# A change to a kernel

A Trainium2 kernel in Tile for eight cores. Each change is traced through the code before it is run; then its result is given, and at the end why.

## The inputs

From the reference program:

~~~python
D_MODEL = 2048
BATCH = 1
SEQ = 256
DEPTH = 2
N_A_LAYERS = DEPTH // 2
N_B_LAYERS = DEPTH - N_A_LAYERS
EPS = 1e-6
GLA_HEADS = 4
GLA_KEY_DIM = D_MODEL // 2
GLA_VAL_DIM = D_MODEL
GLA_HEAD_K = GLA_KEY_DIM // GLA_HEADS
GLA_HEAD_V = GLA_VAL_DIM // GLA_HEADS
GLA_GATE_RANK = 16
GLA_GATE_NORMALIZER = 16.0
GLA_CHUNK = 64
MOBA_HEADS = 16
MOBA_HEAD_DIM = D_MODEL // MOBA_HEADS
MOBA_BLOCK = 256
MOBA_TOPK = 3
MOBA_Q_CHUNK = 32
REL_BUCKETS = 32
REL_MAX_DISTANCE = 128
FFN_HIDDEN = ((8 * D_MODEL // 3 + 255) // 256) * 256
CONV_WIDTH = 3
kernel_name = "yoco_gla_moba_convffn_t5bias"
_drawn_inputs = setup_float32
def setup_float32(seed: int = 0) -> dict:
    key = jax.random.key(0)
    ks = jax.random.split(key, 21)
    f32 = jnp.float32
    def nrm(k, shape, scale):
        return jax.random.normal(k, shape, f32) * scale
    def gain(k, shape):
        return 1.0 + 0.02 * jax.random.normal(k, shape, f32)
    D, KD, VD, R = D_MODEL, GLA_KEY_DIM, GLA_VAL_DIM, GLA_GATE_RANK
    HD = MOBA_HEADS * MOBA_HEAD_DIM
    F = FFN_HIDDEN
    return {
        "x": nrm(ks[0], (BATCH, SEQ, D), 1.0),
        "gla_norm": gain(ks[1], (N_A_LAYERS, D)),
        "gla_w_in": nrm(ks[2], (N_A_LAYERS, D, 2 * KD + 2 * VD), D ** -0.5),
        "gla_gk_w1": nrm(ks[3], (N_A_LAYERS, D, R), D ** -0.5),
        "gla_gk_w2": nrm(ks[4], (N_A_LAYERS, R, KD), R ** -0.5),
        "gla_gk_b": nrm(ks[5], (N_A_LAYERS, KD), 0.1),
        "gla_o_norm": gain(ks[6], (N_A_LAYERS, GLA_HEAD_V)),
        "gla_w_out": nrm(ks[7], (N_A_LAYERS, VD, D), VD ** -0.5),
        "kv_norm": gain(ks[8], (D,)),
        "kv_w": nrm(ks[9], (D, 2 * HD), D ** -0.5),
        "k_norm_w": gain(ks[10], (MOBA_HEAD_DIM,)),
        "moba_norm": gain(ks[11], (N_B_LAYERS, D)),
        "moba_w_q": nrm(ks[12], (N_B_LAYERS, D, HD), D ** -0.5),
        "moba_q_norm": gain(ks[13], (N_B_LAYERS, MOBA_HEAD_DIM)),
        "moba_w_out": nrm(ks[14], (N_B_LAYERS, HD, D), HD ** -0.5),
        "rel_bias": nrm(ks[15], (REL_BUCKETS, MOBA_HEADS), 0.2),
        "ffn_norm": gain(ks[16], (DEPTH, D)),
        "ffn_w_up": nrm(ks[17], (DEPTH, D, 2 * F), D ** -0.5),
        "ffn_conv_w": nrm(ks[18], (DEPTH, CONV_WIDTH, 2 * F), CONV_WIDTH ** -0.5),
        "ffn_conv_b": nrm(ks[19], (DEPTH, 2 * F), 0.02),
        "ffn_w_down": nrm(ks[20], (DEPTH, F, D), F ** -0.5),
    }
def setup_float32(seed=0):
    import zlib
    import numpy as np
    out = dict(_drawn_inputs(seed))
    spreads = {}
    factors = {'gla_o_norm': 4.389,
     'kv_norm': 8.0,
     'k_norm_w': 8.0,
     'moba_norm': 8.0,
     'moba_q_norm': 8.0,
     'ffn_norm': 3.051,
     'ffn_conv_b': 3.02,
     'rel_bias': 3.101}
    for name, (base, spread) in spreads.items():
        noise = np.random.default_rng([zlib.crc32(name.encode()), seed]).standard_normal(out[name].shape)
        drawn = base * np.exp(spread * noise) if base else spread * noise
        out[name] = __import__('jax').numpy.asarray(drawn.astype(out[name].dtype))
    for name, factor in factors.items():
        out[name] = (out[name] * factor).astype(out[name].dtype)
    return out
def setup_inputs():
    return {k: jnp.asarray(v).astype(jnp.bfloat16) for k, v in setup_float32(0).items()}
~~~

## The kernel

This version passes the check below. Parts that the changes do not touch are left out, as marked.

~~~python
import math
import ml_dtypes
import numpy as np
import concourse.bass as bass
from concourse import mybir
ACT = mybir.ActivationFunctionType
ALU = mybir.AluOpType
AX = mybir.AxisListType
BF = mybir.dt.bfloat16
F32 = mybir.dt.float32
HF = mybir.dt.float16
G8 = [list(range(8))]
C8 = ("core_a", "core_b", "hbm")
EPS = 1e-6
H = 128
FH = 704
def input_shard_spec():
    return {
        "gla_gk_w2": (None, None, ("core_a", "core_b")),
        "gla_gk_b": (None, ("core_a", "core_b")),
        "gla_o_norm": (None, "hbm"),
        "gla_w_out": (None, None, C8),
# ... lines 23 to 43 left out
def kernel(tc, ins, outs):
    nc = tc.nc
    out = outs[0]
    mm = nc.tensor.matmul
    V, S, P = nc.vector, nc.scalar, nc.gpsimd
# ... lines 49 to 54 left out
    with ExitStack() as st:
        cst = st.enter_context(tc.sbuf_pool(name="cst", bufs=1))
        wp = st.enter_context(tc.sbuf_pool(name="wp", bufs=1))
        wk = st.enter_context(tc.sbuf_pool(name="wk", bufs=2))
        rcv = st.enter_context(tc.sbuf_pool(name="rcv", bufs=1))
        ps = st.enter_context(tc.psum_pool(name="ps", bufs=1))
        drp = st.enter_context(tc.tile_pool(name="drp", bufs=1, space=bass.MemoryType.DRAM))
        st.enter_context(tc.manual_schedule())
        oall = [rcv.tile([128, 8, 2, H], HF, name=f"oall{i}") for i in range(2)]
        hall = [rcv.tile([128, 8, 2, H], HF, name=f"hall{i}") for i in range(2)]
        o5 = [rcv.tile([128, 8, 2, H], HF, name=f"o5{i}") for i in range(2)]
        hid1 = [rcv.tile([128, 8, 3, H], HF, name=f"hid1{i}") for i in range(2)]
        hid2 = [rcv.tile([128, 8, 3, H], HF, name=f"hid2{i}") for i in range(2)]
        fin = [o5[i][:].bitcast(BF).rearrange("p c m t -> p c (m t)") for i in range(2)]
        dnr = [hid1[i][:].rearrange("p c j t -> p (c j t)")[:, 0:2048].rearrange("p (c f) -> p c f", c=8) for i in range(2)]
        dns = [hid2[i][:].rearrange("p c j t -> p (c j t)")[:, 0:2048].rearrange("p (c f) -> p c f", c=8) for i in range(2)]
        ssr = [rcv.tile([128, 8, 1], F32, name=f"ssr{i}") for i in range(8)]
        idf = cst.tile([128, 128], F32, name="idf")
        P.memset(idf[:], 1.0)
        P.affine_select(out=idf[:], in_=idf[:], pattern=[[1, 128]], compare_op=ALU.is_equal, fill=0.0, base=0, channel_multiplier=-1)
        idb = cst.tile([128, 128], BF, name="idb")
        V.tensor_copy(idb[:], idf[:])
        idh = cst.tile([128, 128], HF, name="idh")
        V.tensor_copy(idh[:], idf[:])
        x = ins["x"]
        xb = wp.tile([128, 5, 2048], BF, name="xb", tag="wd")
        xt = [xb[:, i, :] for i in range(2)]
        xw = [xb[:, 2 + i, :].bitcast(HF).rearrange("p (j t) -> p j t", j=16) for i in range(2)]
        for i in range(2):
            nc.scalar.dma_start(out=xt[i], in_=x[0, i * H:(i + 1) * H, :])
        pid = nc.sync.partition_id()
        head = nc.sync.snap(pid // 2)
        gnorm = cst.tile([128, 16], BF, name="gnorm")
        nc.scalar.dma_start(out=gnorm[:], in_=ins["gla_norm"][0, :].rearrange("(p j) -> p j", p=128))
        w1 = cst.tile([128, 16, 16], BF, name="w1")
        nc.scalar.dma_start(out=w1[:], in_=ins["gla_gk_w1"][0, :, :].rearrange("(p j) r -> p j r", p=128))
        w2 = cst.tile([17, 256], BF, name="w2")
        nc.scalar.dma_start(out=w2[0:16, :], in_=ins["gla_gk_w2"][0, :, :])
        nc.scalar.dma_start(out=w2[16:17, :], in_=ins["gla_gk_b"][0:1, :])
        warm = cst.tile([1, 1], F32, name="warm")
        V.memset(warm[:], 0.0)
        S.activation(warm[:], warm[:], ACT.Exp)
        shared = [t[:] for t in (*oall, *hall, *o5, *hid1, *hid2, *ssr)]
        cc = st.enter_context(tc.collective(replica_groups=G8, shared_outs=shared, sems=30))
        sems = list(cc.sems)
        def bcast(dst, src, a2a=False):
            s = sems.pop(0)
            if a2a:
                n = cc.remote_dma_broadcast_einops(dst, src, remote_sem=s, rearrange="R p S f -> S p R f")
            else:
                n = cc.remote_dma_broadcast_einops(dst, src, remote_sem=s, repeat="R p f -> S p R f")
            cc.wait_inc(s, n, acquire=[dst])
        def w8(nm):
            return wp.tile([128, 16, 256], BF, name=nm, tag="w8", bufs=5)
        wi = ins["gla_w_in"]
        def load_in(nm, off):
            t = w8(nm)
            nc.sync.dma_start(out=t[:], in_=wi[0, :, bass.ds(off, 256)].rearrange("(p j) c -> p j c", p=128))
            return t
        wv = wp.tile([128, 16, 272], BF, name="wv", tag="up01")
# ... lines 115 to 118 left out
        vec = cst.tile([12, 128], BF, name="vec")
        relb = cst.tile([33, 2], BF, name="relb")
        V.memset(relb[:], 1.0)
        oht = cst.tile([33, 384], BF, name="oht")
        pmask = cst.tile([128, 8], F32, name="pmask")
        nc.sync.dma_start(out=pmask[:], in_=pm_d[bass.ds(pid, 1), :].partition_broadcast(128))
        xs = cst.tile([128, 2, 256], BF, name="xs")
        nc.sync.dma_start(out=xs[:], in_=x[0, :, bass.ds(pid * 256, 256)].rearrange("(i p) c -> p i c", p=128))
        cvw = cst.tile([16, FH], BF, name="cvw")
# ... lines 128 to 131 left out
        def gate(d, g):
            if g is not None:
                tc.add_manual_dep(d.ins, g.ins.name, mybir.DependencyInfo(mybir.DependencyClass.Sync, mybir.DependencyReason.DATA), reason="pace")
        def load_w8(nm, src, g=None):
            t = w8(nm)
            d = nc.sync.dma_start(out=t[:], in_=src.rearrange("(k p) c -> p k c", p=128))
            gate(d, g)
            return t
        CW = (384, 320)
        def up_tiles(L):
            return {(au, ci): wp.tile([128, 16, 384 if (au, ci) != (1, 1) else 320], BF, name=f"up{L}{au}{ci}", tag=f"up{au}{ci}")
                    for ci in range(2) for au in range(2)}
        def up_piece(L, up, n, g=None):
            ci, au, kh = n // 4, (n // 2) % 2, n % 2
            w = CW[ci]
            src = ins["ffn_w_up"][L, kh * 1024:(kh + 1) * 1024, bass.ds(pid * FH + (au * 8 * FH + ci * 384), w)]
            d = nc.sync.dma_start(out=up[au, ci][:, kh * 8:(kh + 1) * 8, 0:w], in_=src.rearrange("(k p) c -> p k c", p=128))
            gate(d, g)
        def load_down(L, g=None):
            if L == 0:
                t = wp.tile([128, 5, 2048], BF, name="wd0", tag="wd")
                th = th0
                wsrc = ins["ffn_w_down"]
                for j in range(5):
                    d = nc.sync.dma_start(out=t[:, j, :], in_=wsrc[0, bass.ds(pid * FH + j * 128, 128), :])
                    gate(d, g)
                nc.sync.dma_start(out=th[64:128, :], in_=wsrc[0, bass.ds(pid * FH + 640, 64), :])
                return t, th
            t = wp.tile([128, 8, 5, 256], BF, name=f"wd{L}", tag="wd")
            th = wp.tile([128, 8, 256], BF, name=f"wdh{L}", tag="wdh")
            cs = bass.ds(pid * 256, 256)
            for c in range(8):
                d = nc.sync.dma_start(out=t[:, c, :, :], in_=ins["ffn_w_down"][L, c * FH:c * FH + 640, cs].rearrange("(j p) n -> p j n", p=128))
                gate(d, g)
            d = nc.sync.dma_start(out=th[64:128, :, :], in_=ins["ffn_w_down"][L, :, cs].rearrange("(c r) n -> r c n", r=FH)[640:704, :, :])
            return t, th
        onf = cst.tile([128, 128], F32, name="onf")
        V.memset(onf[:], 1.0)
        onb = cst.tile([128, 128], BF, name="onb")
        V.memset(onb[:], 1.0)
        nhalf = cst.tile([128, 1], F32, name="nhalf")
        V.memset(nhalf[:], -0.5)
        th0 = wp.tile([128, 2048], BF, name="wdh0", tag="wdh")
        V.memset(th0[0:64, :], 0.0)
        smask = cst.tile([128, 4, 64], F32, name="smask")
# ... lines 177 to 179 left out
        for i in range(2):
            t = cst.tile([17, 128], HF, name=f"tsb{i}")
            V.memset(t[:], 1.0)
            tsb.append(t)
        def mmt(shape, dt=F32, nm="mm"):
            return ps.tile(shape, dt, name=nm, tag="mm", bufs=5)
        def smt(shape, dt=F32, nm="sm"):
            return ps.tile(shape, dt, name=nm, tag="sm", bufs=3)
        def bc2(ap, n):
            return ap.unsqueeze(1).to_broadcast([128, n, ap.shape[-1]])
        def bcast_col(col, nm):
            dg = wk.tile([128, 128], F32, name="dg", tag="dg")
            V.tensor_scalar(dg[:], idf[:], col, None, ALU.mult)
            p = smt([128, 128], nm="bcp")
            mm(p[:], onf[:], dg[:], start=True, stop=True)
            return p
        h = cst.tile([128, 2, 256], F32, name="h")
        rtok = []
        for i in range(2):
            ss = wk.tile([128, 1], F32, name="xss")
            S.activation(xb[:, 4, :], xt[i], ACT.Square, accum_out=ss[:])
            for b in range(2):
                pt = ps.tile([128, 8, 128], BF, name="ptr", tag="mm", bufs=5)
                xv = xt[i].rearrange("t (p j) -> t p j", j=16)
                for j in range(8):
                    nc.tensor.transpose(pt[:, j, :], xv[:, :, b * 8 + j], idb[:])
                V.tensor_tensor(xw[i][:, b * 8:(b + 1) * 8, :], pt[:], gnorm[:, b * 8:(b + 1) * 8].unsqueeze(2).to_broadcast([128, 8, 128]), ALU.mult)
            ms = wk.tile([128, 1], F32, name="xms")
            P.tensor_scalar(ms[:], ss[:], 1.0 / 2048, EPS, ALU.mult, ALU.add)
            rs = cst.tile([128, 1], F32, name=f"xrs{i}")
            P.tensor_tensor(rs[:], ms[:], nhalf[:], ALU.pow)
            rtok.append(rs)
        V.tensor_copy(wv[:, :, 256:272], w1[:])
        for r0, r1, ap in ((0, 2, ins["gla_o_norm"][0, :]), (6, 8, ins["ffn_norm"][0, :]), (2, 4, ins["kv_norm"][:]),
                           (4, 6, ins["moba_norm"][0, :]), (8, 10, ins["ffn_norm"][1, :]), (10, 11, ins["k_norm_w"][:]),
                           (11, 12, ins["moba_q_norm"][0, :])):
            P.dma_start(out=vec[r0:r1, :], in_=ap.rearrange("(m p) -> m p", p=128))
        P.dma_start(out=relb[0:32, :], in_=ins["rel_bias"][:, :])
        P.dma_start(out=oht[:], in_=oh_d[:, :])
        vt = []
        tkt = []
        for i in range(2):
# ... lines 222 to 224 left out
            v = cst.tile([128, 256], HF, name=f"vt{i}", tag=f"gv{i}")
            S.activation(v[:], p[:, 0:256], ACT.Copy, scale=rtok[i][:])
            vt.append(v)
            t = wk.tile([128, 16], HF, name="tkt")
            V.tensor_scalar(t[:], p[:, 256:272], rtok[i][:], None, ALU.mult)
            tkt.append(t)
        for i in range(2):
            pt = smt([16, 128], HF, nm="tps")
            nc.tensor.transpose(pt[:], tkt[i][:], idh[:])
            V.tensor_copy(tsb[i][0:16, :], pt[:])
        def proj_T(w, i, nm, mid=None):
            p = mmt([128, 2, 128], nm=nm)
            for m in range(2):
                for j in range(16):
                    mm(p[:, m, :], w[:, j, m * 128:(m + 1) * 128], xw[i][:, j, :], start=(j == 0), stop=(j == 15))
                if mid is not None and m == 0:
                    mid()
            return p
        gke = []
        pgs = []
        def gk_start():
            for i in range(2):
                pg = smt([128, 2, 128], nm="gkp")
                for m in range(2):
                    mm(pg[:, m, :], w2[:, m * 128:(m + 1) * 128], tsb[i][:], start=True, stop=True)
                e = wk.tile([128, 256], F32, name="gke", tag="s0")
                pgf = pg[:].rearrange("p m t -> p (m t)")
                S.activation(e[:], pgf, ACT.Abs)
                S.activation(e[:], e[:], ACT.Exp, scale=-1.0)
                gke.append(e)
                pgs.append(pgf)
        pqs = [proj_T(wq, 0, "pq", gk_start)]
        rbc = []
        for i in range(2):
            bp = bcast_col(rtok[i][:], "rb")
            rb = cst.tile([128, 128], F32, name=f"rbc{i}", tag=f"gr{i}")
# ... lines 261 to 266 left out
        for i in range(2):
            ls = wk.tile([128, 256], F32, name="gkls", tag="s1")
            V.scalar_tensor_tensor(ls[:], pgs[i], 0.0, gke[i][:], ALU.min, ALU.subtract)
            b = wk.tile([128, 4, 64], F32, name="gkb", tag="s2")
            V.tensor_tensor_scan(b[:].rearrange("p c t -> p (c t)"), smask[:].rearrange("p c t -> p (c t)"), ls[:], 0.0, ALU.mult, ALU.add)
            d = wk.tile([128, 4, 64], F32, name="gkd", tag="s3")
            V.tensor_tensor(d[:], b[:, :, 63:64].to_broadcast([128, 4, 64]), b[:], ALU.subtract)
            eb = wk.tile([128, 2, 128], F32, name=f"eb{i}", tag="s5")
            S.activation(eb[:].rearrange("p m (c t) -> p (m c) t", c=2), b[:], ACT.Exp, scale=1.0 / 16)
            en = wk.tile([128, 2, 128], F32, name=f"en{i}", tag="s6")
            S.activation(en[:].rearrange("p m (c t) -> p (m c) t", c=2), b[:], ACT.Exp, scale=-1.0 / 16)
            ee = wk.tile([128, 2, 128], F32, name=f"ee{i}", tag="s7")
            S.activation(ee[:].rearrange("p m (c t) -> p (m c) t", c=2), d[:], ACT.Exp, scale=1.0 / 16)
            dc = cst.tile([128, 2, 2], F32, name=f"dc{i}")
# ... lines 281 to 290 left out
        KE = cst.tile([128, 2, 128], F32, name="KE", tag="g0")
        QX = cst.tile([128, 2, 128], F32, name="QX", tag="g1")
        for i in range(2):
            pq = pqs[i]
            q = cst.tile([128, 2, 128], F32, name=f"qd{i}")
# ... lines 296 to 300 left out
        for i in range(2):
            pk = proj_T(wkk, i, "pk")
            ka = cst.tile([128, 2, 128], F32, name=f"KA{i}", tag=f"ga{i}")
            kb = cst.tile([128, 2, 128], F32, name=f"KB{i}")
# ... lines 305 to 313 left out
        vecs = cst.tile([128, 12], F32, name="vecs")
        qnw = cst.tile([128, 1], F32, name="qnw")
        onw = cst.tile([128, 2], F32, name="onw")
        def small_vecs():
            pvv = smt([128, 12], BF, nm="pvec")
            nc.tensor.transpose(pvv[:], vec[:], idb[0:12, 0:12])
            V.tensor_copy(vecs[:], pvv[:])
            V.tensor_scalar(qnw[:], vecs[:, 11:12], 128.0 ** -0.5, None, ALU.mult)
            V.tensor_scalar(onw[:], vecs[:, 0:2], 0.5, None, ALU.mult)
            for i in range(2):
                pxs = smt([128, 2, 128], BF, nm="pxs")
                for m in range(2):
                    nc.tensor.transpose(pxs[:, m, :], xs[:, i, m * 128:(m + 1) * 128], idb[:])
                V.tensor_copy(h[:, :, i * H:(i + 1) * H], pxs[:])
        bias = cst.tile([128, 2, 256], BF, name="bias")
        skew = cst.tile([128, 2, 384], BF, name="skew", tag="ga0")
        def build_bias():
            rbl = cst.tile([33, 2, 128], BF, name="rbl")
            V.tensor_copy(rbl[:], relb[:].unsqueeze(2).to_broadcast([33, 2, 128]))
            for hd in range(2):
                pb = smt([128, 384], nm="pb")
                mm(pb[:], rbl[:, hd, :], oht[:], start=True, stop=True)
                V.tensor_copy(skew[:, hd, :], pb[:])
        def load_bias():
            scr = drp.tile([2, 128 * 384], BF, name="scr")
            nc.sync.dma_start(out=scr[:, :].rearrange("h (q j) -> q h j", j=384), in_=skew[:])
            nc.sync.dma_start(out=bias[:], in_=scr[:, 127:127 + 128 * 383].rearrange("h (q j) -> q h j", j=383)[:, :, 0:256])
        def gla_scores(i):
# ... lines 342 to 346 left out
            a = cst.tile([128, 128], HF, name=f"att{i}")
# ... lines 348 to 350 left out
            if i == 1:
                for j in range(2):
                    mm(p[:, 1, :], KE[:, j, :], QX[:, j, :], start=(j == 0), stop=(j == 1))
                ax = cst.tile([128, 128], HF, name="attx")
                S.copy(ax[:], p[:, 1, :])
            return a, ax
        def gla_out(i, a, ax):
            p = mmt([128, 2, 128], nm="pO")
            for m in range(2):
                if i == 1:
                    mm(p[:, m, :], vt[0][:, m * 128:(m + 1) * 128], ax[:], start=True, stop=False)
                mm(p[:, m, :], vt[i][:, m * 128:(m + 1) * 128], a[:], start=(i == 0), stop=True)
            sq = wk.tile([128, 2, 128], BF, name="osq", tag="s3")
            S.activation(sq[:], p[:], ACT.Square)
            return p, sq
        def col_sum(sq, nm):
            p = smt([128, 1], nm="cs")
            for m in range(2):
                mm(p[:], sq[:, m, :], onb[:, 0:1], start=(m == 0), stop=(m == 1))
            r = wk.tile([128, 1], F32, name="csr")
            d = V.tensor_copy(r[:], p[:])
            return r, d
        ssi = [0]
        def send_ss(rd):
            r, _ = rd
            t = ssr[ssi[0]]
            ssi[0] += 1
            bcast(t[:], r[:])
            return t
        def proj_g(pgt, i, m):
            for j in range(16):
                mm(pgt[:, m, :], wg[:, j, m * 128:(m + 1) * 128], xw[i][:, j, :], start=(j == 0), stop=(j == 15))
        def gla_gate(pgt, p, i):
            g = wk.tile([128, 2, 128], F32, name="gg", tag="s0")
            V.tensor_tensor(g[:], pgt[:], bc2(rbc[i][:], 2), ALU.mult)
            e = wk.tile([128, 2, 128], F32, name="ge", tag="s1")
            S.activation(e[:], g[:], ACT.Tanh, scale=0.5)
            V.scalar_tensor_tensor(e[:], e[:], 1.0, g[:], ALU.add, ALU.mult)
            o = wk.tile([128, 2, 128], F32, name="og", tag="s4")
            for m in range(2):
                V.scalar_tensor_tensor(o[:, m, :], e[:, m, :], onw[:, m:m + 1], p[:, m, :], ALU.mult, ALU.mult)
            return o
        def gla_rstd(sr):
            tmp = wk.tile([128, 8], F32, name="ptmp")
            V.tensor_tensor(tmp[:], sr[:].rearrange("p r o -> p (r o)"), pmask[:], ALU.mult)
            s1 = wk.tile([128, 1], F32, name="ps1")
            V.reduce_sum(s1[:], tmp[:], AX.X)
            V.tensor_scalar(s1[:], s1[:], 1.0 / 512, EPS, ALU.mult, ALU.add)
            P.tensor_tensor(s1[:], s1[:], nhalf[:], ALU.pow)
            return s1
        def gla_send(s1, o, i):
            bp = bcast_col(s1[:], "ob")
            pl = wk.tile([128, 2, 128], HF, name="opl", tag="s7")
            d = V.tensor_tensor(pl[:], o[:], bc2(bp[:], 2), ALU.mult)
            bcast(oall[i][:].rearrange("p c m t -> p c (m t)"), pl[:].rearrange("p m t -> p (m t)"))
            return d
# ... lines 407 to 415 left out
        rA = col_sum(sqA, "o")
        srA = send_ss(rA)
        aB, axB = gla_scores(1)
        proj_g(pgB, 1, 1)
        s1A = gla_rstd(srA)
        pB, sqB = gla_out(1, aB, axB)
        dA = gla_send(s1A, oA, 0)
        rB = col_sum(sqB, "o")
        srB = send_ss(rB)
        oB = gla_gate(pgB, pB, 1)
        build_bias()
        s1B = gla_rstd(srB)
        dB = gla_send(s1B, oB, 1)
        wo = load_w8("wo", ins["gla_w_out"][0, :, :])
        up0 = up_tiles(0)
        for n in range(4):
            up_piece(0, up0, n)
        up_piece(0, up0, 4, rA[1])
        up_piece(0, up0, 5, dA)
        up_piece(0, up0, 6, dB)
        load_bias()
        cw = cst.tile([128, 6, 16], F32, name="cw")
        pcw = smt([128, 6, 16], BF, nm="pcw")
        for j in range(5):
            nc.tensor.transpose(pcw[:, j, :], cvw[:, j * 128:(j + 1) * 128], idb[0:16, 0:16])
        pcw2 = smt([128, 2, 16], BF, nm="pcw2")
        nc.tensor.transpose(pcw2[:, 0, :], cvw[:, 576:704], idb[0:16, 0:16])
        nc.tensor.transpose(pcw2[0:64, 1, :], cvw[:, 640:704], idb[0:16, 0:16])
        V.tensor_copy(cw[:, 0:5, 0:8], pcw[:, 0:5, 0:8])
        V.tensor_scalar(cw[:, 0:5, 8:16], pcw[:, 0:5, 8:16], 0.5, None, ALU.mult)
        V.tensor_copy(cw[0:64, 5, 0:8], pcw2[0:64, 1, 0:8])
        V.tensor_scalar(cw[64:128, 5, 0:8], pcw2[64:128, 0, 8:16], 0.5, None, ALU.mult)
        def resid_send(p, i, sends):
            sl = slice(i * H, (i + 1) * H)
            V.tensor_tensor(h[:, :, sl], p, h[:, :, sl], ALU.add)
            first = None
            for n, (dst, vi) in enumerate(sends):
                pl = wk.tile([128, 2, 128], HF, name="hpl", tag="s6" if n == 0 else "s5")
                S.activation(pl[:, 0, :], h[:, 0, sl], ACT.Copy, scale=vecs[:, vi:vi + 1])
                d = V.tensor_scalar(pl[:, 1, :], h[:, 1, sl], vecs[:, vi + 1:vi + 2], None, ALU.mult)
                first = first or d
                bcast(dst[:].rearrange("p c m t -> p c (m t)"), pl[:].rearrange("p m t -> p (m t)"))
            sq = wk.tile([128, 2, 128], BF, name="hsq", tag="s7")
            S.activation(sq[:], h[:, :, sl], ACT.Square)
            return sq, d
        def out_proj(w, src, i, nm):
            p = mmt([128, 2, 128], nm=nm)
            for m in range(2):
                for k in range(16):
                    mm(p[:, m, :], w[:, k, m * 128:(m + 1) * 128], src[i][:, k // 2, k % 2, :], start=(k == 0), stop=(k == 15))
            return p
        def tok_stat(ssx):
            s1 = wk.tile([128, 1], F32, name="ts1", bufs=4)
            V.reduce_sum(s1[:], ssx[:].rearrange("p r o -> p (r o)"), AX.X)
            V.tensor_scalar(s1[:], s1[:], 1.0 / 2048, EPS, ALU.mult, ALU.add)
            return s1
        def tok_rstd(ms):
            rs = wk.tile([128, 1], F32, name="trs", bufs=4)
            P.tensor_tensor(rs[:], ms[:], nhalf[:], ALU.pow)
            return rs
        ssx = [None, None]
        pa = out_proj(wo, oall, 0, "pwo")
        sqa, gA = resid_send(pa[:], 0, [(hall[0], 6)])
        up_piece(0, up0, 7, gA)
        pb_ = out_proj(wo, oall, 1, "pwo")
        ssx[0] = send_ss(col_sum(sqa, "h"))
        sqb, gB = resid_send(pb_[:], 1, [(hall[1], 6)])
        hbuf = cst.tile([128, 11, 2 + 256], HF, name="hbuf")
        V.memset(hbuf[:, :, 0:2], 0.0)
        class Up:
            def __init__(self, L, i, up, send):
                self.L, self.i, self.up, self.send = L, i, up, send
                self.rb = wk.tile([128, 128], F32, name="frb", tag="frb")
                self.pay = [wk.tile([128, 3, 128], HF, name=f"hp{k}", tag=f"s{4 + k}") for k in range(2)]
                self.lo = 2 + i * H
                self.pend = None
                self.last = None
            def stats(self):
                rs = tok_rstd(tok_stat(ssx[self.i]))
                bp = bcast_col(rs[:], "fb")
                S.copy(self.rb[:], bp[:])
            def wcol(self, j, au, t):
                L = self.L
                if j == 5:
                    au = 0
                c = au * 8 + (L * 3 + t if t < 3 else 6 + L)
                return cw[:, j, c:c + 1]
            def tile(self, j, hook=None):
                L, i, up, lo = self.L, self.i, self.up, self.lo
                p = mmt([128, 2, 128], nm="pup")
                ci, o = j // 3, (j % 3) * 128
                na = 2 if j < 5 else 1
                if j == 5 and i == 0:
                    V.tensor_copy(up[0, 1][:, :, 320:384], up[1, 1][:, :, 256:320])
                for au in range(na):
                    w = 128
                    for k in range(16):
                        mm(p[:, au, :], up[au, ci][:, k, o:o + w], hall[i][:, k // 2, k % 2, :], start=(k == 0), stop=(k == 15))
                    if hook is not None and au == 0:
                        hook()
                acc = wk.tile([128, 2, 128], F32, name="acc", tag=f"s{j % 2}")
                hb = hbuf[:, 2 * j:2 * j + na, :]
                V.tensor_tensor(hb[:, :, lo:lo + H], p[:, 0:na, :], bc2(self.rb[:], na), ALU.mult)
                for au in range(na):
                    S.activation(acc[:, au, :], hb[:, au, lo:lo + H], ACT.Identity, bias=self.wcol(j, au, 3), scale=self.wcol(j, au, 2))
                self.flush()
                for t in (1, 0):
                    for au in range(na):
                        V.scalar_tensor_tensor(acc[:, au, :], hb[:, au, lo - 2 + t:lo - 2 + t + H], self.wcol(j, au, t), acc[:, au, :], ALU.mult, ALU.add)
                si = wk.tile([128, 2, 128], F32, name="si", tag="s2")
                if j < 5:
                    S.activation(si[:, 0, :], acc[:, 0, :], ACT.Tanh, scale=0.5)
                else:
                    S.activation(si[64:128, 0, :], acc[0:64, 0, :], ACT.Tanh, scale=0.5)
                    S.activation(si[64:128, 1, :], acc[0:64, 0, :], ACT.Copy)
                self.pend = (j, acc, si)
            def flush(self):
                if self.pend is None:
                    return
                j, acc, si = self.pend
                self.pend = None
                dst = self.pay[j // 3][:, j % 3, :]
                if j < 5:
                    V.scalar_tensor_tensor(si[:, 1, :], si[:, 0, :], 1.0, acc[:, 0, :], ALU.add, ALU.mult)
                    self.last = V.tensor_tensor(dst, si[:, 1, :], acc[:, 1, :], ALU.mult)
                else:
                    V.memset(dst[0:64, :], 0.0)
                    V.scalar_tensor_tensor(si[64:128, 1, :], si[64:128, 0, :], 1.0, si[64:128, 1, :], ALU.add, ALU.mult)
                    self.last = V.tensor_tensor(dst[64:128, :], si[64:128, 1, :], acc[64:128, 0, :], ALU.mult)
                if self.send and j in (2, 5):
                    dstb = (hid1 if j == 2 else hid2)[self.i]
                    bcast(dstb[:].rearrange("p c j t -> p c (j t)"), self.pay[j // 3][:].rearrange("p j t -> p (j t)"))
        uA, uB = Up(0, 0, up0, False), Up(0, 1, up0, False)
        def hookA():
            ssx[1] = send_ss(col_sum(sqb, "h"))
            uA.stats()
        uA.tile(0, hookA)
        uA.tile(1)
        uA.tile(2)
        wd, wdh = load_down(0)
        wkvk = load_w8("wkvk", ins["kv_w"][:, bass.ds(pid * 256, 256)])
        wkvv = load_w8("wkvv", ins["kv_w"][:, bass.ds(pid * 256 + 2048, 256)])
        wqq = load_w8("wqq", ins["moba_w_q"][0, :, :])
        wmo = load_w8("wmo", ins["moba_w_out"][0, :, :])
        uB.tile(0, uB.stats)
        uB.tile(1)
        uB.tile(2)
        for j in range(3, 6):
            uA.tile(j)
            uB.tile(j)
        up1 = up_tiles(1)
        uA.flush()
        uB.flush()
        def down0(u, i, hook=None):
            d = None
            for c in range(8):
                p = mmt([128, 2, 128], nm="pdn")
                for m in range(2):
                    n0 = c * 256 + m * 128
                    for j in range(6):
                        l = wd[:, j, n0:n0 + 128] if j < 5 else wdh[:, n0:n0 + 128]
                        mm(p[:, m, :], l, u.pay[j // 3][:, j % 3, :], start=(j == 0), stop=(j == 5))
                pf = p[:].rearrange("p m t -> p (m t)")
                if c % 2:
                    d = V.tensor_copy(dns[i][:, c, :], pf)
                else:
                    S.copy(dns[i][:, c, :], pf)
                if c == 5 and hook is not None:
                    hook()
            bcast(dnr[i], dns[i], a2a=True)
            return d
        def sum8(i):
            p = mmt([128, 2, 128], nm="ps8")
            for r in range(8):
                mm(p[:].rearrange("p m t -> p (m t)"), idh[:], dnr[i][:, r, :], start=(r == 0), stop=(r == 7))
            return p
        for n in range(2):
            up_piece(1, up1, n)
        kA = down0(uA, 0)
        up_piece(1, up1, 2, kA)
        st2 = {}
        def hookD():
            p = sum8(0)
            st2[0] = resid_send(p[:], 0, [(hall[0], 2), (oall[0], 4)])
            up_piece(1, up1, 3, st2[0][1])
        kB = down0(uB, 1, hookD)
        up_piece(1, up1, 4, kB)
        ssx[0] = send_ss(col_sum(st2[0][0], "h"))
        kn = cst.tile([128, 2, 256], HF, name="kn", tag="g0")
        vm = [None, None]
        qn = [None, None]
        rsx = [None, None]
        etx = [None, None]
        def pr(p, o, w, src, i):
            for k in range(16):
                mm(p[:, o:o + 256], src[i][:, k // 2, k % 2, :], w[:, k, :], start=(k == 0), stop=(k == 15))
        def stat(i):
            ms = tok_stat(ssx[i])
            rsx[i] = tok_rstd(ms)
            etx[i] = wk.tile([128, 1], F32, name="et")
            V.tensor_scalar(etx[i][:], ms[:], EPS, None, ALU.mult)
        def pvm(i):
            pv = mmt([128, 256], nm="pmv")
            pr(pv, 0, wkvv, hall, i)
            v = cst.tile([128, 256], HF, name=f"vm{i}", tag=f"gv{i}")
            S.activation(v[:], pv[:], ACT.Copy, scale=rsx[i][:])
            vm[i] = v
        def norm(i, p):
            sq = wk.tile([128, 128], BF, name="qsq", tag="s0")
            ss = wk.tile([128, 4], F32, name="qss")
            for a in range(4):
                S.activation(sq[:], p[:, a * 128:(a + 1) * 128], ACT.Square, accum_out=ss[:, a:a + 1])
            V.tensor_scalar(ss[:], ss[:], 1.0 / 128, etx[i][:], ALU.mult, ALU.add)
            P.tensor_tensor(ss[:], ss[:], nhalf[:].to_broadcast([128, 4]), ALU.pow)
            y = wk.tile([128, 4, 128], HF, name="qy", tag="s5")
            V.tensor_tensor(y[:], p[:].rearrange("p (a f) -> p a f", a=4), ss[:].unsqueeze(2).to_broadcast([128, 4, 128]), ALU.mult)
            return y
        def norm_T(i, y):
            pt = smt([128, 4, 128], HF, nm="qkT")
            for a in range(4):
                nc.tensor.transpose(pt[:, a, :], y[:, a, :], idh[:])
            q = cst.tile([128, 2, 128], HF, name=f"qn{i}", tag=f"gr{i}")
            V.tensor_scalar(q[:], pt[:, 0:2, :], qnw[:], None, ALU.mult)
            V.tensor_scalar(kn[:, :, i * H:(i + 1) * H], pt[:, 2:4, :], vecs[:, 10:11], None, ALU.mult)
            qn[i] = q
        def scores(i):
            ns = 128 * (i + 1)
            p = mmt([128, 2, ns], nm="psc")
            for hd in range(2):
                mm(p[:, hd, :], qn[i][:, hd, :], kn[:, hd, 0:ns], start=True, stop=False)
                mm(p[:, hd, :], idb[:], bias[:, hd, 256 - ns:256], start=False, stop=True)
            nm = wk.tile([128, 2], F32, name="nmx")
            V.tensor_reduce(nm[:], p[:], AX.X, ALU.max, negate=True)
            pe = wk.tile([128, 2, 256], BF, name="pe", tag="s2")
            sm = wk.tile([128, 2], F32, name="psum")
            for hd in range(2):
                S.activation(pe[:, hd, 0:ns], p[:, hd, :], ACT.Exp, bias=nm[:, hd:hd + 1], accum_out=sm[:, hd:hd + 1])
            V.reciprocal(sm[:], sm[:])
            for hd in range(2):
                V.tensor_scalar(pe[:, hd, 0:ns], pe[:, hd, 0:ns], sm[:, hd:hd + 1], None, ALU.mult)
            return pe
        def attn_out(i, pe):
            ptt = smt([128, 2, 2, 128], BF, nm="ptt")
            pts = wk.tile([128, 2, 2, 128], BF, name="pts", tag="s3")
            po = mmt([128, 2, 128], nm="pmo")
            for hd in range(2):
                for s in range(i + 1):
                    nc.tensor.transpose(ptt[:, hd, s, :], pe[:, hd, s * 128:(s + 1) * 128], idb[:])
                V.tensor_copy(pts[:, hd, 0:i + 1, :], ptt[:, hd, 0:i + 1, :])
            for hd in range(2):
                for s in range(i + 1):
                    mm(po[:, hd, :], vm[s][:, hd * 128:(hd + 1) * 128], pts[:, hd, s, :], start=(s == 0), stop=(s == i))
            pl = wk.tile([128, 2, 128], HF, name="mopl", tag="s4")
            d = V.tensor_copy(pl[:], po[:])
            bcast(o5[i][:].rearrange("p c m t -> p c (m t)"), pl[:].rearrange("p m t -> p (m t)"))
            return d
        pqA = mmt([128, 512], nm="pqk")
        pr(pqA, 256, wkvk, hall, 0)
        p = sum8(1)
        st2[1] = resid_send(p[:], 1, [(hall[1], 2), (oall[1], 4)])
        up_piece(1, up1, 5, st2[1][1])
        pr(pqA, 0, wqq, oall, 0)
        stat(0)
        ssx[1] = send_ss(col_sum(st2[1][0], "h"))
        yA = norm(0, pqA)
        pvm(0)
        pqB = mmt([128, 512], nm="pqk")
        pr(pqB, 256, wkvk, hall, 1)
        pr(pqB, 0, wqq, oall, 1)
        stat(1)
        norm_T(0, yA)
        yB = norm(1, pqB)
        peA = scores(0)
        pvm(1)
        norm_T(1, yB)
        mA = attn_out(0, peA)
        up_piece(1, up1, 6, mA)
        peB = scores(1)
        mB = attn_out(1, peB)
        up_piece(1, up1, 7, mB)
        pa = out_proj(wmo, o5, 0, "pmw")
        sqa, gA = resid_send(pa[:], 0, [(hall[0], 8)])
        pb_ = out_proj(wmo, o5, 1, "pmw")
        ssx[0] = send_ss(col_sum(sqa, "h"))
        sqb, gB = resid_send(pb_[:], 1, [(hall[1], 8)])
        wd1, wdh1 = load_down(1, gB)
        uA, uB = Up(1, 0, up1, True), Up(1, 1, up1, True)
        h3t = oall[0][:].bitcast(F32).rearrange("p c m t -> p (c m t)")[:, 0:512].rearrange("p (i f) -> p i f", i=2)
        uA.tile(0, hookA)
        for j in range(1, 6):
            uA.tile(j)
        uA.flush()
        for i in range(2):
            pt = smt([128, 256], nm="h3p")
            for m in range(2):
                nc.tensor.transpose(pt[:, m * 128:(m + 1) * 128], h[:, m, i * H:(i + 1) * H], idf[:])
            V.tensor_copy(h3t[:, i, :], pt[:])
        uB.tile(0, uB.stats)
        for j in range(1, 6):
            uB.tile(j)
        uB.flush()
        for i in range(2):
            p = mmt([128, 256], nm="pfd")
            n = 0
            for j in range(6):
                for c in range(8):
                    ht = (hid1 if j < 3 else hid2)[i][:, c, j % 3, :]
                    if j < 5:
                        l, r = ht, wd1[:, c, j, :]
                    else:
                        l, r = ht[64:128, :], wdh1[64:128, c, :]
                    mm(p[:], l, r, start=(n == 0), stop=(n == 47))
                    n += 1
            ob = wk.tile([128, 256], BF, name="ob", tag="s4")
            V.tensor_tensor(ob[:], p[:], h3t[:, i, :], ALU.add)
            bcast(fin[i], ob[:])
            nc.sync.dma_start(out=out[0, i * H:(i + 1) * H, :], in_=o5[i][:].bitcast(BF).rearrange("p c m t -> p (c m t)"))
~~~

## The check

Each version is built for the chip and then run in the instruction-level simulator with its race detector on. The run must end, and the outputs must be finite and agree with the reference within bounds. A version can fail by a data race, a semaphore race, a deadlock, NaN or inf, wrong values, a read of memory that it has not written, or a refusal by the build. The simulator fills memory that was never written with NaN and refuses most reads of bytes that still belong to an earlier tile. Tile gives a tile its slot at its first write; tiles of one tag take their slots in the order in which the code first writes them, while other ready work may be reordered; a deadlock over slots is found when the kernel is built.

## Change 1, to the kernel above

~~~diff
--- before.py
+++ after.py
@@ -80,14 +80,15 @@
         xb = wp.tile([128, 5, 2048], BF, name="xb", tag="wd")
         xt = [xb[:, i, :] for i in range(2)]
         xw = [xb[:, 2 + i, :].bitcast(HF).rearrange("p (j t) -> p j t", j=16) for i in range(2)]
+        w1 = cst.tile([128, 16, 16], BF, name="w1")
         for i in range(2):
             nc.scalar.dma_start(out=xt[i], in_=x[0, i * H:(i + 1) * H, :])
+            if i == 0:
+                nc.scalar.dma_start(out=w1[:], in_=ins["gla_gk_w1"][0, :, :].rearrange("(p j) r -> p j r", p=128))
         pid = nc.sync.partition_id()
         head = nc.sync.snap(pid // 2)
         gnorm = cst.tile([128, 16], BF, name="gnorm")
         nc.scalar.dma_start(out=gnorm[:], in_=ins["gla_norm"][0, :].rearrange("(p j) -> p j", p=128))
-        w1 = cst.tile([128, 16, 16], BF, name="w1")
-        nc.scalar.dma_start(out=w1[:], in_=ins["gla_gk_w1"][0, :, :].rearrange("(p j) r -> p j r", p=128))
         w2 = cst.tile([17, 256], BF, name="w2")
         nc.scalar.dma_start(out=w2[0:16, :], in_=ins["gla_gk_w2"][0, :, :])
         nc.scalar.dma_start(out=w2[16:17, :], in_=ins["gla_gk_b"][0:1, :])
@@ -95,7 +96,7 @@
         V.memset(warm[:], 0.0)
         S.activation(warm[:], warm[:], ACT.Exp)
         shared = [t[:] for t in (*oall, *hall, *o5, *hid1, *hid2, *ssr)]
-        cc = st.enter_context(tc.collective(replica_groups=G8, shared_outs=shared, sems=30))
+        cc = st.enter_context(tc.collective(replica_groups=G8, shared_outs=shared, sems=32))
         sems = list(cc.sems)
         def bcast(dst, src, a2a=False):
             s = sems.pop(0)
@@ -193,6 +194,7 @@
             p = smt([128, 128], nm="bcp")
             mm(p[:], onf[:], dg[:], start=True, stop=True)
             return p
+        P.tensor_copy(wv[:, :, 256:272], w1[:])
         h = cst.tile([128, 2, 256], F32, name="h")
         rtok = []
         for i in range(2):
@@ -209,7 +211,6 @@
             rs = cst.tile([128, 1], F32, name=f"xrs{i}")
             P.tensor_tensor(rs[:], ms[:], nhalf[:], ALU.pow)
             rtok.append(rs)
-        V.tensor_copy(wv[:, :, 256:272], w1[:])
         for r0, r1, ap in ((0, 2, ins["gla_o_norm"][0, :]), (6, 8, ins["ffn_norm"][0, :]), (2, 4, ins["kv_norm"][:]),
                            (4, 6, ins["moba_norm"][0, :]), (8, 10, ins["ffn_norm"][1, :]), (10, 11, ins["k_norm_w"][:]),
                            (11, 12, ins["moba_q_norm"][0, :])):
@@ -423,7 +424,6 @@
         rB = col_sum(sqB, "o")
         srB = send_ss(rB)
         oB = gla_gate(pgB, pB, 1)
-        build_bias()
         s1B = gla_rstd(srB)
         dB = gla_send(s1B, oB, 1)
         wo = load_w8("wo", ins["gla_w_out"][0, :, :])
@@ -433,7 +433,6 @@
         up_piece(0, up0, 4, rA[1])
         up_piece(0, up0, 5, dA)
         up_piece(0, up0, 6, dB)
-        load_bias()
         cw = cst.tile([128, 6, 16], F32, name="cw")
         pcw = smt([128, 6, 16], BF, nm="pcw")
         for j in range(5):
@@ -458,11 +457,13 @@
             sq = wk.tile([128, 2, 128], BF, name="hsq", tag="s7")
             S.activation(sq[:], h[:, :, sl], ACT.Square)
             return sq, d
-        def out_proj(w, src, i, nm):
+        def out_proj(w, src, i, nm, mid=None):
             p = mmt([128, 2, 128], nm=nm)
             for m in range(2):
                 for k in range(16):
                     mm(p[:, m, :], w[:, k, m * 128:(m + 1) * 128], src[i][:, k // 2, k % 2, :], start=(k == 0), stop=(k == 15))
+                if mid is not None and m == 0:
+                    mid()
             return p
         def tok_stat(ssx):
             s1 = wk.tile([128, 1], F32, name="ts1", bufs=4)
@@ -473,13 +474,16 @@
             rs = wk.tile([128, 1], F32, name="trs", bufs=4)
             P.tensor_tensor(rs[:], ms[:], nhalf[:], ALU.pow)
             return rs
+        build_bias()
         ssx = [None, None]
         pa = out_proj(wo, oall, 0, "pwo")
         sqa, gA = resid_send(pa[:], 0, [(hall[0], 6)])
         up_piece(0, up0, 7, gA)
-        pb_ = out_proj(wo, oall, 1, "pwo")
-        ssx[0] = send_ss(col_sum(sqa, "h"))
+        def ss_a():
+            ssx[0] = send_ss(col_sum(sqa, "h"))
+        pb_ = out_proj(wo, oall, 1, "pwo", ss_a)
         sqb, gB = resid_send(pb_[:], 1, [(hall[1], 6)])
+        load_bias()
         hbuf = cst.tile([128, 11, 2 + 256], HF, name="hbuf")
         V.memset(hbuf[:, :, 0:2], 0.0)
         class Up:
@@ -490,6 +494,7 @@
                 self.lo = 2 + i * H
                 self.pend = None
                 self.last = None
+                self.ps = {}
             def stats(self):
                 rs = tok_rstd(tok_stat(ssx[self.i]))
                 bp = bcast_col(rs[:], "fb")
@@ -500,19 +505,22 @@
                     au = 0
                 c = au * 8 + (L * 3 + t if t < 3 else 6 + L)
                 return cw[:, j, c:c + 1]
-            def tile(self, j, hook=None):
-                L, i, up, lo = self.L, self.i, self.up, self.lo
+            def mm(self, j, hook=None):
+                i, up = self.i, self.up
                 p = mmt([128, 2, 128], nm="pup")
                 ci, o = j // 3, (j % 3) * 128
                 na = 2 if j < 5 else 1
-                if j == 5 and i == 0:
-                    V.tensor_copy(up[0, 1][:, :, 320:384], up[1, 1][:, :, 256:320])
                 for au in range(na):
                     w = 128
                     for k in range(16):
                         mm(p[:, au, :], up[au, ci][:, k, o:o + w], hall[i][:, k // 2, k % 2, :], start=(k == 0), stop=(k == 15))
                     if hook is not None and au == 0:
                         hook()
+                self.ps[j] = p
+            def ew(self, j):
+                lo = self.lo
+                na = 2 if j < 5 else 1
+                p = self.ps[j]
                 acc = wk.tile([128, 2, 128], F32, name="acc", tag=f"s{j % 2}")
                 hb = hbuf[:, 2 * j:2 * j + na, :]
                 V.tensor_tensor(hb[:, :, lo:lo + H], p[:, 0:na, :], bc2(self.rb[:], na), ALU.mult)
@@ -546,23 +554,25 @@
                     dstb = (hid1 if j == 2 else hid2)[self.i]
                     bcast(dstb[:].rearrange("p c j t -> p c (j t)"), self.pay[j // 3][:].rearrange("p j t -> p (j t)"))
         uA, uB = Up(0, 0, up0, False), Up(0, 1, up0, False)
-        def hookA():
+        def ss_b():
             ssx[1] = send_ss(col_sum(sqb, "h"))
-            uA.stats()
-        uA.tile(0, hookA)
-        uA.tile(1)
-        uA.tile(2)
+        def run_up(seq):
+            prev = None
+            for u, j, hook in seq:
+                u.mm(j, hook)
+                if prev is not None:
+                    prev[0].ew(prev[1])
+                prev = (u, j)
+            prev[0].ew(prev[1])
+        def uh_copy():
+            V.tensor_copy(up0[0, 1][:, :, 320:384], up0[1, 1][:, :, 256:320])
         wd, wdh = load_down(0)
         wkvk = load_w8("wkvk", ins["kv_w"][:, bass.ds(pid * 256, 256)])
         wkvv = load_w8("wkvv", ins["kv_w"][:, bass.ds(pid * 256 + 2048, 256)])
         wqq = load_w8("wqq", ins["moba_w_q"][0, :, :])
         wmo = load_w8("wmo", ins["moba_w_out"][0, :, :])
-        uB.tile(0, uB.stats)
-        uB.tile(1)
-        uB.tile(2)
-        for j in range(3, 6):
-            uA.tile(j)
-            uB.tile(j)
+        run_up([(uA, 0, ss_b), (uA, 1, uA.stats), (uA, 2, None), (uB, 0, uB.stats), (uB, 1, None), (uB, 2, None),
+                (uA, 3, uh_copy), (uB, 3, None), (uA, 4, None), (uA, 5, None), (uB, 4, None), (uB, 5, uA.flush)])
         up1 = up_tiles(1)
         uA.flush()
         uB.flush()
@@ -580,7 +590,7 @@
                     d = V.tensor_copy(dns[i][:, c, :], pf)
                 else:
                     S.copy(dns[i][:, c, :], pf)
-                if c == 5 and hook is not None:
+                if c == 3 and hook is not None:
                     hook()
             bcast(dnr[i], dns[i], a2a=True)
             return d
@@ -589,17 +599,14 @@
             for r in range(8):
                 mm(p[:].rearrange("p m t -> p (m t)"), idh[:], dnr[i][:, r, :], start=(r == 0), stop=(r == 7))
             return p
-        for n in range(2):
+        for n in range(4):
             up_piece(1, up1, n)
         kA = down0(uA, 0)
-        up_piece(1, up1, 2, kA)
         st2 = {}
         def hookD():
             p = sum8(0)
             st2[0] = resid_send(p[:], 0, [(hall[0], 2), (oall[0], 4)])
-            up_piece(1, up1, 3, st2[0][1])
         kB = down0(uB, 1, hookD)
-        up_piece(1, up1, 4, kB)
         ssx[0] = send_ss(col_sum(st2[0][0], "h"))
         kn = cst.tile([128, 2, 256], HF, name="kn", tag="g0")
         vm = [None, None]
@@ -620,10 +627,15 @@
             v = cst.tile([128, 256], HF, name=f"vm{i}", tag=f"gv{i}")
             S.activation(v[:], pv[:], ACT.Copy, scale=rsx[i][:])
             vm[i] = v
-        def norm(i, p):
+        def k_squares(p):
+            ss = wk.tile([128, 4], F32, name="qss")
+            sq = wk.tile([128, 128], BF, name="ksq", tag="s1")
+            for a in range(2, 4):
+                S.activation(sq[:], p[:, a * 128:(a + 1) * 128], ACT.Square, accum_out=ss[:, a:a + 1])
+            return ss
+        def norm(i, p, ss):
             sq = wk.tile([128, 128], BF, name="qsq", tag="s0")
-            ss = wk.tile([128, 4], F32, name="qss")
-            for a in range(4):
+            for a in range(2):
                 S.activation(sq[:], p[:, a * 128:(a + 1) * 128], ACT.Square, accum_out=ss[:, a:a + 1])
             V.tensor_scalar(ss[:], ss[:], 1.0 / 128, etx[i][:], ALU.mult, ALU.add)
             P.tensor_tensor(ss[:], ss[:], nhalf[:].to_broadcast([128, 4]), ALU.pow)
@@ -641,20 +653,21 @@
         def scores(i):
             ns = 128 * (i + 1)
             p = mmt([128, 2, ns], nm="psc")
+            nm = wk.tile([128, 2], F32, name="nmx")
+            pe = wk.tile([128, 2, 256], BF, name="pe", tag="s2")
+            sm = wk.tile([128, 2], F32, name="psum")
             for hd in range(2):
                 mm(p[:, hd, :], qn[i][:, hd, :], kn[:, hd, 0:ns], start=True, stop=False)
                 mm(p[:, hd, :], idb[:], bias[:, hd, 256 - ns:256], start=False, stop=True)
-            nm = wk.tile([128, 2], F32, name="nmx")
-            V.tensor_reduce(nm[:], p[:], AX.X, ALU.max, negate=True)
-            pe = wk.tile([128, 2, 256], BF, name="pe", tag="s2")
-            sm = wk.tile([128, 2], F32, name="psum")
+                V.tensor_reduce(nm[:, hd:hd + 1], p[:, hd, :], AX.X, ALU.max, negate=True)
+                S.activation(pe[:, hd, 0:ns], p[:, hd, :], ACT.Exp, bias=nm[:, hd:hd + 1], accum_out=sm[:, hd:hd + 1])
+            return pe, sm
+        def attn_out(i, pesm):
+            pe, sm = pesm
+            ns = 128 * (i + 1)
             for hd in range(2):
-                S.activation(pe[:, hd, 0:ns], p[:, hd, :], ACT.Exp, bias=nm[:, hd:hd + 1], accum_out=sm[:, hd:hd + 1])
-            V.reciprocal(sm[:], sm[:])
-            for hd in range(2):
+                V.reciprocal(sm[:, hd:hd + 1], sm[:, hd:hd + 1])
                 V.tensor_scalar(pe[:, hd, 0:ns], pe[:, hd, 0:ns], sm[:, hd:hd + 1], None, ALU.mult)
-            return pe
-        def attn_out(i, pe):
             ptt = smt([128, 2, 2, 128], BF, nm="ptt")
             pts = wk.tile([128, 2, 2, 128], BF, name="pts", tag="s3")
             po = mmt([128, 2, 128], nm="pmo")
@@ -671,20 +684,23 @@
             return d
         pqA = mmt([128, 512], nm="pqk")
         pr(pqA, 256, wkvk, hall, 0)
+        kssA = k_squares(pqA)
         p = sum8(1)
         st2[1] = resid_send(p[:], 1, [(hall[1], 2), (oall[1], 4)])
+        up_piece(1, up1, 4, st2[1][1])
         up_piece(1, up1, 5, st2[1][1])
         pr(pqA, 0, wqq, oall, 0)
         stat(0)
         ssx[1] = send_ss(col_sum(st2[1][0], "h"))
-        yA = norm(0, pqA)
+        yA = norm(0, pqA, kssA)
         pvm(0)
         pqB = mmt([128, 512], nm="pqk")
         pr(pqB, 256, wkvk, hall, 1)
+        kssB = k_squares(pqB)
         pr(pqB, 0, wqq, oall, 1)
         stat(1)
         norm_T(0, yA)
-        yB = norm(1, pqB)
+        yB = norm(1, pqB, kssB)
         peA = scores(0)
         pvm(1)
         norm_T(1, yB)
@@ -695,38 +711,39 @@
         up_piece(1, up1, 7, mB)
         pa = out_proj(wmo, o5, 0, "pmw")
         sqa, gA = resid_send(pa[:], 0, [(hall[0], 8)])
-        pb_ = out_proj(wmo, o5, 1, "pmw")
-        ssx[0] = send_ss(col_sum(sqa, "h"))
+        pb_ = out_proj(wmo, o5, 1, "pmw", ss_a)
         sqb, gB = resid_send(pb_[:], 1, [(hall[1], 8)])
         wd1, wdh1 = load_down(1, gB)
         uA, uB = Up(1, 0, up1, True), Up(1, 1, up1, True)
         h3t = oall[0][:].bitcast(F32).rearrange("p c m t -> p (c m t)")[:, 0:512].rearrange("p (i f) -> p i f", i=2)
-        uA.tile(0, hookA)
-        for j in range(1, 6):
-            uA.tile(j)
-        uA.flush()
-        for i in range(2):
-            pt = smt([128, 256], nm="h3p")
-            for m in range(2):
-                nc.tensor.transpose(pt[:, m * 128:(m + 1) * 128], h[:, m, i * H:(i + 1) * H], idf[:])
-            V.tensor_copy(h3t[:, i, :], pt[:])
-        uB.tile(0, uB.stats)
-        for j in range(1, 6):
-            uB.tile(j)
+        def h3_tok():
+            for i in range(2):
+                pt = smt([128, 256], nm="h3p")
+                for m in range(2):
+                    nc.tensor.transpose(pt[:, m * 128:(m + 1) * 128], h[:, m, i * H:(i + 1) * H], idf[:])
+                S.copy(h3t[:, i, :], pt[:])
+        def uh_copy1():
+            V.tensor_copy(up1[0, 1][:, :, 320:384], up1[1, 1][:, :, 256:320])
+        run_up([(uA, 0, ss_b), (uA, 1, uA.stats), (uA, 2, None), (uA, 3, uB.stats), (uA, 4, uh_copy1), (uA, 5, h3_tok)]
+               + [(uB, j, uA.flush if j == 1 else None) for j in range(6)])
         uB.flush()
         for i in range(2):
-            p = mmt([128, 256], nm="pfd")
-            n = 0
-            for j in range(6):
-                for c in range(8):
-                    ht = (hid1 if j < 3 else hid2)[i][:, c, j % 3, :]
-                    if j < 5:
-                        l, r = ht, wd1[:, c, j, :]
-                    else:
-                        l, r = ht[64:128, :], wdh1[64:128, c, :]
-                    mm(p[:], l, r, start=(n == 0), stop=(n == 47))
-                    n += 1
-            ob = wk.tile([128, 256], BF, name="ob", tag="s4")
-            V.tensor_tensor(ob[:], p[:], h3t[:, i, :], ALU.add)
-            bcast(fin[i], ob[:])
-            nc.sync.dma_start(out=out[0, i * H:(i + 1) * H, :], in_=o5[i][:].bitcast(BF).rearrange("p c m t -> p (c m t)"))
+            fo = o5[i][:].bitcast(BF).rearrange("p c m t -> p (c m t)")
+            for q in range(2):
+                w = 128
+                p = mmt([128, w], nm="pfd")
+                n = 0
+                for j in range(6):
+                    for c in range(8):
+                        ht = (hid1 if j < 3 else hid2)[i][:, c, j % 3, :]
+                        if j < 5:
+                            l, r = ht, wd1[:, c, j, q * w:(q + 1) * w]
+                        else:
+                            l, r = ht[64:128, :], wdh1[64:128, c, q * w:(q + 1) * w]
+                        mm(p[:], l, r, start=(n == 0), stop=(n == 47))
+                        n += 1
+                ob = wk.tile([128, w], BF, name="ob", tag="s4")
+                V.tensor_tensor(ob[:], p[:], h3t[:, i, q * w:(q + 1) * w], ALU.add)
+                dst = fo[:, q * 1024:(q + 1) * 1024].rearrange("p (c f) -> p c f", c=8)
+                bcast(dst, ob[:])
+                nc.sync.dma_start(out=out[0, i * H:(i + 1) * H, :].rearrange("t (c a f) -> t c a f", c=8, a=2)[:, :, q, :], in_=dst)
~~~

### Trace

**Step 1. The diff in order.**
- `w1`: its load moves between the two `xt` loads.
- `sems=30` becomes `sems=32`.
- The `w1` copy into `wv[:, :, 256:272]` moves from Vector to GpSimd, ahead of the `xt` loop.
- `build_bias` moves after `cw`, and `load_bias` after the second `resid_send`.
- `out_proj` gains `mid`; `ss_a` sends the statistic from it.
- `Up.tile` splits into `mm` and `ew`, with `self.ps`; `run_up` staggers them; `uh_copy` is a hook.
- `load_down(0)` and four w8 loads precede all up tiles.
- The `down0` hook fires at c == 3; pieces 2 to 5 of `up1` change gates.
- `k_squares` splits off from `norm`, with `ksq` on tag s1.
- `scores` works per head; normalisation moves to `attn_out`.
- `h3_tok` uses ScalarE; layer 1 uses `run_up`.
- The final product is sent in two 128-column halves, through halves of `o5[i]`.

**Step 2. Semaphore count.** `send_ss` runs 8 times and the `oall` sends are 2. Layer 0 `hall` sends are 2, `down0` 2, `st2` 4, `o5` 2, the last `hall` 2, `hid` 4 and the final ones 2. That is 28 before, out of 30. Now the final sends are 4, making 30 out of 32. `sems.pop(0)` never empties, and each send owns its semaphore.

**Step 3. `wv` and `w1`.** The tensor copy is bf16, SBUF to SBUF, with no PSUM operand, so it is legal on GpSimd. `w1` is written by the DMA earlier in code. The `wv` load is in left-out lines; the copy's columns 256:272 are the same as before, and the reader `p[:, 256:272]` comes later in code. GpSimd now waits for `w1` before the `ms` work, and that DMA depends on nothing from GpSimd.

**Step 4. Bias.** `skew` has tag ga0, shared with `KA0`, whose uses precede the new place. `pb` takes one of three sm banks after `pcw` and `pcw2` are read by the `cw` copies. `load_bias` writes `scr` and then reads it; Tile orders that through `scr`. `bias` is first read in `scores(0)`, far later. On the sync queue `load_bias` follows piece 7, gated on `gA`, which does not need `bias`. No cycle.

**Step 5. `mid` and closures.** `ss_a` reads `sqa` at call time. Both calls happen after the matching `sqa, gA = resid_send(...)`. It fires after `m == 0` stopped, so the open bank has no unfinished group, and `col_sum` uses a sm bank. `ss_b` reads `sqb`, set before both `run_up` calls. `ssx` is a mutated list.

**Step 6. Names in `Up`.** Does `mm(p[:, au, :], ...)` inside method `mm` call itself? A class body is not an enclosing scope for its methods, so the name resolves to `mm = nc.tensor.matmul`. `ew` uses `lo`, `na`, `p` and `self`; the removed `i` and `up` are not used in its remainder. `self.ps` does not hide the pool inside `mmt`.

**Step 7. `rb` before use.** First trips: mm(A0, ss_b), mm(A1, uA.stats), ew(A0). So `rb` is written before its first read. mm(B0, uB.stats) precedes ew(B0). In layer 1 `uB.stats` runs at A3, after `ss_b` at A0 set `ssx[1]`. The j = 5 hooks fire too, as au = 0 exists.

**Step 8. Slots in layer 0.** The ew order is A0 A1 A2 B0 B1 B2 A3 B3 A4 A5 B4 B5. `acc` is allocated before the flush, `si` after it.
- B2 needs an s0 slot: A2 is pending, B0 was flushed in ew(B1), so one is free.
- A3 needs s1: A1 is free.
- B3: A3 is pending, B1 was flushed.
- A4 needs s0: A2 was flushed at A3, B2 at B3.
- A5 needs s1: B3 is pending, A3 was flushed at A4.
- B4 needs s0: A4 was flushed at A5. `uA.flush` at mm(B5) flushes A5 before ew(B4).
- B5 needs s1: A5 and, in ew(B4), B3 are flushed.

On tag s2 at most one pending tile of the other half is held at each `si` allocation. Does a slot rotate rather than come free? While A2 pends through B0 to B2, two slots suffice only with free-slot choice; the language gives slots from a free pool, which closes it.

**Step 9. Layer 1 and PSUM slots.** ew(A5) follows mm(B0); `uA.flush` at mm(B1) then sends `hid2[0]` before ew(B0). `B1` finds s1 free. Two `pup` banks live at once fit the five mm banks. `hbuf` columns of A are written before B reads `lo-2`.

**Step 10. `uh_copy`.** At A3 (A4 in layer 1) it fills columns 320:384 of tile (0,1) from 256:320 of (1,1). Pieces 4 to 7 are loaded by code before it, and the only readers, mm of j = 5, come after it. Good in both layers.

**Step 11. `down0` and pieces.** At c == 3 `sum8(0)` needs `dnr[0]`, sent by all `down0(uA)` beforehand. The n == 1 `hpl` on s5 needs a slot: `uB.pay[1]` holds one, `uA.pay[1]` is finished. A peer's `hall[0]` send requires this core's a2a, which follows every A matmul reading `hall[0]`. Pieces 0 to 3 go to the two ci = 0 tiles, released after B2; Tile waits for that. Pieces 4 and 5 come after `st2[1]`, still before use.

**Step 12. `k_squares`.** It reads columns 256:512 after their group stops. The later q group's `start=True` clears bits, not data, per the Trainium skill's PSUM page, so k stays. All four `ss` columns are written before `V.tensor_scalar`. Two `qss` slots cover A and B.

**Step 13. `scores`.** Head 0 is reduced and exponentiated while head 1 uses the same bank. Could PE, Vector and ScalarE collide? The PSUM page makes that an error, but Tile serialises different engines on one bank within a tensor. The clear by head 1 harms no open group. `sm` and `pe` of A are consumed in `attn_out(0)` before `scores(1)`; each head is scaled before its transposes.

**Step 14. `h3_tok`.** `h` is complete after the second `resid_send`. ScalarE reads PSUM and writes fp32 into `oall[0]`, last read by `pr(pqA, 0, wqq, oall, 0)`; its peers' final writes were awaited by that read. The reader at the end follows in code.

**Step 15. Final halves.** `fo` has 2048 bf16 columns; q takes 0:1024 or 1024:2048, eight blocks of 128. Output column is c·256 + q·128 + f, matching `wd1[..., q*w:(q+1)*w]` and `h3t`. Shapes [128, 8, 128] agree. Could a peer write `o5` during `out_proj(wmo, o5)`? A peer sends after receiving this core's `hid2[i]`, whose computation follows both projections through the `hall` exchange. The halves are disjoint, so the first output DMA does not meet the second send. The third `ob` reuses an s4 slot after its send; Tile orders it.

**Step 16. Weighing.** `_bucket_table`, `gla_scores` and `input_shard_spec` are partly left out and unchanged. No fault was found. The riskiest new access is the remote write into halves of `o5[i]`, closed by the matmuls waiting on `hid2[i]` and the disjoint `dst`. The forecast is a pass.

Verdict before the run: it passes the check (chance of passing: 84 in 100).

### Result

The version passed the check.

## Why change 1 passed

A near version read memory that it had not written, or went out of bounds:

~~~text
concourse.bass_interp.WorkerFailure: Worker process crashed during simulation: 2 (exit code 1), 6 (exit code 1)
Worker 2 raised RuntimeError: Attempt to read data for sbuf tensor hid20_121 (id: 14) accessed memory that's uninitialized
(The other workers' errors are in this exception's `raised`, and on stderr.)
~~~

From that version to this one:

~~~diff
--- before.py
+++ after.py
@@ -573,5 +573,5 @@
         wmo = load_w8("wmo", ins["moba_w_out"][0, :, :])
         run_up([(uA, 0, ss_b), (uA, 1, uA.stats), (uA, 2, None), (uB, 0, uB.stats), (uB, 1, None), (uB, 2, None),
-                (uA, 3, uh_copy), (uB, 3, None), (uA, 4, None), (uA, 5, None), (uB, 4, None), (uB, 5, None)])
+                (uA, 3, uh_copy), (uB, 3, None), (uA, 4, None), (uA, 5, None), (uB, 4, None), (uB, 5, uA.flush)])
         up1 = up_tiles(1)
         uA.flush()
@@ -726,5 +726,5 @@
             V.tensor_copy(up1[0, 1][:, :, 320:384], up1[1, 1][:, :, 256:320])
         run_up([(uA, 0, ss_b), (uA, 1, uA.stats), (uA, 2, None), (uA, 3, uB.stats), (uA, 4, uh_copy1), (uA, 5, h3_tok)]
-               + [(uB, j, uA.flush if j == 0 else None) for j in range(6)])
+               + [(uB, j, uA.flush if j == 1 else None) for j in range(6)])
         uB.flush()
         for i in range(2):
~~~

The easiest place to break is the last flush of `uA` in layer 1. `run_up` calls `u.mm(j, hook)` before the previous tile's `ew`, so a hook acts on the state from before that `ew`. Inside `uB.mm(0)` the pending tile of `uA` is still j = 4, because `ew` of A5 runs only afterwards. The near version flushed there. That emptied j = 4; `ew(5)` then set `self.pend` again, and only `uB.flush()` followed the run. The branch `if self.send and j in (2, 5)` therefore never ran for `uA` with j = 5, and `hid2[0]` got no broadcast and no `wait_inc`. That call only declares a count for which later accesses of `dst` wait, so without it the final product read `hid2[0]` with no arrival to wait for.

The message names `hid20_121`, the tile `hid2` with i = 0. Its local use as `dns[0]` had filled only 2048 of 3072 columns per partition. In the product's loop order, the first blocks outside them are likely j = 3, c = 6 (columns 2304 to 2431).

`uA.flush if j == 1` closes this: `ew` of A5 precedes `uB.mm(1)`, so the hook takes j = 5 and sends. The other differing line, `(uB, 5, uA.flush)` in layer 0, does not bear on the message: `self.send` is False there, and `uA.flush()` after the run already flushed j = 5. The rule is the code's call order; the uninitialized read is the message's. In the kernel before the change, `uA.flush()` stood after all `uA` tiles. The near version on a chip was not run; it would likely multiply stale bytes.

The trace in hindsight. The forecast was right. Step 9 decided it: "ew(A5) follows mm(B0); `uA.flush` at mm(B1) then sends `hid2[0]` before ew(B0)". That is the order the near version lacked. Step 16 nevertheless ranked the halves of `o5[i]` as the riskiest access and did not return to this flush. One item of step 1 is false: piece 5 of `up1` keeps its gate `st2[1][1]`, so only pieces 2 to 4 change gates. Nothing in the forecast turned on it. Recounted: 28 sends before and 30 now, against 32 semaphores. A deadlock over slots is found when the kernel is built, so the build settles the slot question of step 8. The run shows no fault from the bank sharing of step 13 in the simulator; it does not settle that for the chip. Step 3 rested partly on the left-out `wv` load.

To carry over. When a loop is staggered so that a hook runs before the previous tile's elementwise part, list what is pending at each hook call, and check that the last pending tile of every stream is flushed and its send issued before its receiver is read.
